# Order of the hi and lo products, and their waits, in the first weight chunk of each stage and in the output projections

A Trainium2 kernel in raw Bass, reviewed for correctness before it was run.

## The reference

~~~python
import math
import jax, jax.numpy as jnp
from jax import lax
import numpy as np
D_MODEL = 1024
BATCH = 1
SEQ = 256
DEPTH = 2
N_MIXERS = 2
D_FF = 2816
HG_HEADS = 8
HG_KEY = D_MODEL // HG_HEADS
HG_VAL = D_MODEL // HG_HEADS
HG_CHUNK = 64
FOX_HEADS = 16
FOX_HEAD_DIM = D_MODEL // FOX_HEADS
Q_BLOCK = 128
N_HG_LAYERS = (DEPTH + 1) // 2
N_FOX_LAYERS = DEPTH // 2
EPS = 1e-6
MASK_VALUE = -1e30
MIN_GATE = 1e-30
def rmsnorm(x, g):
    x32 = x.astype(jnp.float32)
    y = x32 * lax.rsqrt(jnp.mean(x32 * x32, axis=-1, keepdims=True) + EPS)
    return (y * g.astype(jnp.float32)).astype(x.dtype)
def swiglu(h, w_in, w_out):
    gate, up = jnp.split(h @ w_in, 2, axis=-1)
    return (jax.nn.silu(gate) * up) @ w_out
def hgrn2_mixer(h, w_in, lb, out_norm_g, w_out):
    B, T, _ = h.shape
    C = HG_CHUNK
    n = T // C
    q, z_f, i, g = jnp.split(h @ w_in, 4, axis=-1)
    z32 = z_f.astype(jnp.float32)
    lb = lb.astype(jnp.float32)
    f = lb + (1.0 - lb) * jax.nn.sigmoid(z32)
    log_f = jnp.log(jnp.maximum(f, MIN_GATE))
    k = (1.0 - lb) * jax.nn.sigmoid(-z32)
    q = jax.nn.silu(q.astype(jnp.float32))
    v = i.astype(jnp.float32)
    def to_chunks(a, d):
        return a.reshape(B, n, C, HG_HEADS, d).transpose(1, 0, 3, 2, 4)
    qc, kc, lfc = to_chunks(q, HG_KEY), to_chunks(k, HG_KEY), to_chunks(log_f, HG_KEY)
    vc = to_chunks(v, HG_VAL)
    causal = jnp.tril(jnp.ones((C, C), dtype=bool))[:, :, None]
    def step(S, inp):
        qb, kb, vb, lb_c = inp
        b = jnp.cumsum(lb_c, axis=2)
        o_inter = jnp.einsum('bhtk,bhkv->bhtv', qb * jnp.exp(b), S)
        diff = b[:, :, :, None, :] - b[:, :, None, :, :]
        decay = jnp.where(causal, jnp.exp(jnp.where(causal, diff, 0.0)), 0.0)
        scores = jnp.einsum('bhtk,bhtsk,bhsk->bhts', qb, decay, kb)
        o_intra = jnp.einsum('bhts,bhsv->bhtv', scores, vb)
        b_last = b[:, :, -1:, :]
        k_dec = kb * jnp.exp(b_last - b)
        S_new = jnp.exp(b_last[:, :, 0, :])[..., None] * S + jnp.einsum('bhsk,bhsv->bhkv', k_dec, vb)
        return S_new, o_inter + o_intra
    S0 = jnp.zeros((B, HG_HEADS, HG_KEY, HG_VAL), jnp.float32)
    _, o = lax.scan(step, S0, (qc, kc, vc, lfc))
    o = o.transpose(1, 0, 3, 2, 4).reshape(B, T, HG_HEADS, HG_VAL)
    o = rmsnorm(o, out_norm_g).reshape(B, T, D_MODEL)
    o = o * jax.nn.silu(g.astype(jnp.float32))
    return o.astype(h.dtype) @ w_out
def fox_mixer(h, w_in, b_f, q_norm_g, k_norm_g, w_out):
    B, T, _ = h.shape
    H, Dh = FOX_HEADS, FOX_HEAD_DIM
    nb = T // Q_BLOCK
    D = D_MODEL
    proj = h @ w_in
    q, k, v, g, z_f = jnp.split(proj, [D, 2 * D, 3 * D, 4 * D], axis=-1)
    q = rmsnorm(q.reshape(B, T, H, Dh), q_norm_g).transpose(0, 2, 1, 3)
    k = rmsnorm(k.reshape(B, T, H, Dh), k_norm_g).transpose(0, 2, 1, 3)
    v = v.reshape(B, T, H, Dh).transpose(0, 2, 1, 3)
    log_f = jax.nn.log_sigmoid(z_f.astype(jnp.float32) + b_f.astype(jnp.float32))
    c = jnp.cumsum(log_f, axis=1).transpose(0, 2, 1)
    qb = q.reshape(B, H, nb, Q_BLOCK, Dh).transpose(2, 0, 1, 3, 4)
    cq = c.reshape(B, H, nb, Q_BLOCK).transpose(2, 0, 1, 3)
    scale = 1.0 / math.sqrt(Dh)
    key_pos = jnp.arange(T)
    def block(args):
        qi, cqi, start = args
        s = jnp.einsum('bhqd,bhkd->bhqk', qi, k).astype(jnp.float32) * scale
        s = s + cqi[..., None] - c[:, :, None, :]
        qpos = start + jnp.arange(Q_BLOCK)
        s = jnp.where(key_pos[None, :] <= qpos[:, None], s, MASK_VALUE)
        p = jax.nn.softmax(s, axis=-1)
        return jnp.einsum('bhqk,bhkd->bhqd', p.astype(v.dtype), v)
    o = lax.map(block, (qb, cq, jnp.arange(nb) * Q_BLOCK))
    o = o.transpose(1, 0, 3, 2, 4).reshape(B, T, D)
    o = o * jax.nn.sigmoid(g)
    return o @ w_out
def first_inputs(seed: int = 0) -> dict:
    key = jax.random.key(seed)
    ks = jax.random.split(key, 16)
    f32 = jnp.float32
    D = D_MODEL
    def w(k, shape, fan_in):
        return jax.random.normal(k, shape, f32) * (fan_in ** -0.5)
    return {
        "x": jax.random.normal(ks[0], (BATCH, SEQ, D), f32),
        "norm_g": 1.0 + 0.05 * jax.random.normal(ks[1], (DEPTH, 3, D), f32),
        "ffn_w_in": w(ks[2], (DEPTH, 2, D, 2 * D_FF), D),
        "ffn_w_out": w(ks[3], (DEPTH, 2, D_FF, D), D_FF),
        "hg_w_in": w(ks[4], (N_HG_LAYERS, D, 4 * D), D),
        "hg_lb_logits": 0.5 * jax.random.normal(ks[5], (N_HG_LAYERS, HG_HEADS * HG_KEY), f32),
        "hg_out_norm_g": 1.0 + 0.05 * jax.random.normal(ks[6], (N_HG_LAYERS, HG_VAL), f32),
        "hg_w_out": w(ks[7], (N_HG_LAYERS, D, D), D),
        "fox_w_in": w(ks[8], (N_FOX_LAYERS, D, 4 * D + FOX_HEADS), D),
        "fox_b_f": 2.0 + 0.5 * jax.random.normal(ks[9], (N_FOX_LAYERS, FOX_HEADS), f32),
        "fox_q_norm_g": 1.0 + 0.05 * jax.random.normal(ks[10], (N_FOX_LAYERS, FOX_HEAD_DIM), f32),
        "fox_k_norm_g": 1.0 + 0.05 * jax.random.normal(ks[11], (N_FOX_LAYERS, FOX_HEAD_DIM), f32),
        "fox_w_out": w(ks[12], (N_FOX_LAYERS, D, D), D),
    }
def first_block(x, norm_g, ffn_w_in, ffn_w_out, hg_w_in, hg_lb_logits, hg_out_norm_g, hg_w_out,
              fox_w_in, fox_b_f, fox_q_norm_g, fox_k_norm_g, fox_w_out):
    p = jax.nn.softmax(hg_lb_logits.astype(jnp.float32), axis=0)
    lbs = jnp.cumsum(p, axis=0) - p[0]
    for layer in range(DEPTH):
        j = layer // N_MIXERS
        x = x + 0.5 * swiglu(rmsnorm(x, norm_g[layer, 0]), ffn_w_in[layer, 0], ffn_w_out[layer, 0])
        hn = rmsnorm(x, norm_g[layer, 1])
        if layer % N_MIXERS == 0:
            x = x + hgrn2_mixer(hn, hg_w_in[j], lbs[j], hg_out_norm_g[j], hg_w_out[j])
        else:
            x = x + fox_mixer(hn, fox_w_in[j], fox_b_f[j], fox_q_norm_g[j], fox_k_norm_g[j], fox_w_out[j])
        x = x + 0.5 * swiglu(rmsnorm(x, norm_g[layer, 2]), ffn_w_in[layer, 1], ffn_w_out[layer, 1])
    return x
DEPTH_2 = 1
CHUNK = 64
SB_HEADS = 8
SB_HEAD_DIM = 64
SB_WIDTH = SB_HEADS * SB_HEAD_DIM
DA_HEADS = 4
DA_HEAD_DIM = 64
DA_V_DIM = 2 * DA_HEAD_DIM
DA_QK_WIDTH = DA_HEADS * 2 * DA_HEAD_DIM
DA_V_WIDTH = DA_HEADS * DA_V_DIM
N_SUB = 3
NEG = -1e30
IN_SIZES = (SB_WIDTH, SB_WIDTH, SB_WIDTH, DA_QK_WIDTH, DA_QK_WIDTH, DA_V_WIDTH, D_MODEL, D_MODEL)
IN_WIDTH = sum(IN_SIZES)
IN_SPLITS = tuple(int(v) for v in np.cumsum(IN_SIZES)[:-1])
def rms_norm(x, g):
    x32 = x.astype(jnp.float32)
    y = x32 * lax.rsqrt(jnp.mean(x32 * x32, axis=-1, keepdims=True) + EPS)
    return (y * g.astype(jnp.float32)).astype(x.dtype)
def swiglu_2(u, w_gate, w_up, w_down):
    return (jax.nn.silu(u @ w_gate) * (u @ w_up)) @ w_down
def to_blocks(t):
    b, h, s, d = t.shape
    return t.reshape(b, h, s // Q_BLOCK, Q_BLOCK, d).transpose(2, 0, 1, 3, 4)
def from_blocks(t):
    nb, b, h, qb, d = t.shape
    return t.transpose(1, 2, 0, 3, 4).reshape(b, h, nb * qb, d)
def stick_breaking_attention(q, k, v):
    s_len = q.shape[2]
    scale = 1.0 / math.sqrt(q.shape[-1])
    spos = jnp.arange(s_len)
    tpos = spos.reshape(s_len // Q_BLOCK, Q_BLOCK)
    def block(args):
        qi, ti = args
        z = jnp.einsum('bhqd,bhkd->bhqk', qi, k).astype(jnp.float32) * scale
        before = spos[None, :] < ti[:, None]
        log_fail = jnp.where(before, jax.nn.log_sigmoid(-z), 0.0)
        later = lax.cumsum(log_fail, axis=3, reverse=True) - log_fail
        w = jnp.where(before, jnp.exp(jax.nn.log_sigmoid(z) + later), 0.0)
        return jnp.einsum('bhqk,bhkd->bhqd', w.astype(v.dtype), v)
    return from_blocks(lax.map(block, (to_blocks(q), tpos)))
def differential_attention(q1, q2, k1, k2, v, lam):
    s_len = q1.shape[2]
    n_heads = q1.shape[1]
    scale = 1.0 / math.sqrt(q1.shape[-1])
    slopes = jnp.asarray(2.0 ** (-8.0 * (np.arange(n_heads) + 1) / n_heads), dtype=jnp.float32)
    spos = jnp.arange(s_len)
    tpos = spos.reshape(s_len // Q_BLOCK, Q_BLOCK)
    def block(args):
        qi1, qi2, ti = args
        allowed = (spos[None, :] // CHUNK) <= (ti[:, None] // CHUNK)
        dist = jnp.abs(ti[:, None] - spos[None, :]).astype(jnp.float32)
        bias = -slopes[:, None, None] * dist
        s1 = jnp.einsum('bhqd,bhkd->bhqk', qi1, k1).astype(jnp.float32) * scale + bias
        s2 = jnp.einsum('bhqd,bhkd->bhqk', qi2, k2).astype(jnp.float32) * scale + bias
        p = (jax.nn.softmax(jnp.where(allowed, s1, NEG), axis=-1)
             - lam * jax.nn.softmax(jnp.where(allowed, s2, NEG), axis=-1))
        return jnp.einsum('bhqk,bhkd->bhqd', p.astype(v.dtype), v)
    return from_blocks(lax.map(block, (to_blocks(q1), to_blocks(q2), tpos)))
def token_mixer(u, w_in, lq1, lk1, lq2, lk2, subln, w_branch_sb, w_branch_da, w_out, lambda_init):
    b, s, _ = u.shape
    proj = u @ w_in
    qa, ka, va, qd, kd, vd, ga, gd = jnp.split(proj, IN_SPLITS, axis=-1)
    def heads(t, h):
        return t.reshape(b, s, h, -1).transpose(0, 2, 1, 3)
    ya = stick_breaking_attention(heads(qa, SB_HEADS), heads(ka, SB_HEADS), heads(va, SB_HEADS))
    ya = ya.transpose(0, 2, 1, 3).reshape(b, s, SB_WIDTH)
    qd = qd.reshape(b, s, DA_HEADS, 2, DA_HEAD_DIM).transpose(0, 2, 3, 1, 4)
    kd = kd.reshape(b, s, DA_HEADS, 2, DA_HEAD_DIM).transpose(0, 2, 3, 1, 4)
    f32 = jnp.float32
    lam = (jnp.exp(jnp.sum(lq1.astype(f32) * lk1.astype(f32)))
           - jnp.exp(jnp.sum(lq2.astype(f32) * lk2.astype(f32))) + lambda_init)
    yd = differential_attention(qd[:, :, 0], qd[:, :, 1], kd[:, :, 0], kd[:, :, 1],
                                heads(vd, DA_HEADS), lam)
    yd = rms_norm(yd, subln) * (1.0 - lambda_init)
    yd = yd.transpose(0, 2, 1, 3).reshape(b, s, DA_V_WIDTH)
    merged = jax.nn.sigmoid(ga) * (ya @ w_branch_sb) + jax.nn.sigmoid(gd) * (yd @ w_branch_da)
    return merged @ w_out
def second_inputs(seed: int = 0) -> dict:
    key = jax.random.key(seed)
    ks = jax.random.split(key, 24)
    f32 = jnp.float32
    def dense(k, shape, fan_in):
        return jax.random.normal(k, shape, f32) * fan_in ** -0.5
    L, D, F = DEPTH_2, D_MODEL, D_FF
    return {
        "x": jax.random.normal(ks[0], (BATCH, SEQ, D), f32),
        "c": jax.random.normal(ks[1], (BATCH, D), f32),
        "w_ada": dense(ks[2], (L, D, N_SUB * 3 * D), D),
        "b_ada": 0.01 * jax.random.normal(ks[3], (L, N_SUB * 3 * D), f32),
        "norm_pre": 1.0 + 0.05 * jax.random.normal(ks[4], (L, N_SUB, D), f32),
        "norm_post": 1.0 + 0.05 * jax.random.normal(ks[5], (L, N_SUB, D), f32),
        "ffn1_w_gate": dense(ks[6], (L, D, F), D),
        "ffn1_w_up": dense(ks[7], (L, D, F), D),
        "ffn1_w_down": dense(ks[8], (L, F, D), F),
        "w_in": dense(ks[9], (L, D, IN_WIDTH), D),
        "da_lambda_q1": 0.1 * jax.random.normal(ks[10], (L, DA_HEAD_DIM), f32),
        "da_lambda_k1": 0.1 * jax.random.normal(ks[11], (L, DA_HEAD_DIM), f32),
        "da_lambda_q2": 0.1 * jax.random.normal(ks[12], (L, DA_HEAD_DIM), f32),
        "da_lambda_k2": 0.1 * jax.random.normal(ks[13], (L, DA_HEAD_DIM), f32),
        "da_subln": 1.0 + 0.05 * jax.random.normal(ks[14], (L, DA_V_DIM), f32),
        "w_branch_sb": dense(ks[15], (L, SB_WIDTH, D), SB_WIDTH),
        "w_branch_da": dense(ks[16], (L, DA_V_WIDTH, D), DA_V_WIDTH),
        "w_out": dense(ks[17], (L, D, D), D),
        "ffn2_w_gate": dense(ks[18], (L, D, F), D),
        "ffn2_w_up": dense(ks[19], (L, D, F), D),
        "ffn2_w_down": dense(ks[20], (L, F, D), F),
    }
def second_block(x, c, w_ada, b_ada, norm_pre, norm_post, ffn1_w_gate, ffn1_w_up, ffn1_w_down,
              w_in, da_lambda_q1, da_lambda_k1, da_lambda_q2, da_lambda_k2, da_subln,
              w_branch_sb, w_branch_da, w_out, ffn2_w_gate, ffn2_w_up, ffn2_w_down):
    b = x.shape[0]
    h = x
    for l in range(DEPTH_2):
        lambda_init = 0.8 - 0.6 * math.exp(-0.3 * l)
        mod = (jax.nn.silu(c) @ w_ada[l] + b_ada[l]).reshape(b, N_SUB, 3, D_MODEL)
        def sublayer(h, i, fn, resid_w):
            shift = mod[:, i, 0, None, :]
            scale = mod[:, i, 1, None, :]
            gate = mod[:, i, 2, None, :]
            u = rms_norm(h, norm_pre[l, i]) * (1.0 + scale) + shift
            return h + resid_w * gate * rms_norm(fn(u), norm_post[l, i])
        h = sublayer(h, 0, lambda u: swiglu_2(u, ffn1_w_gate[l], ffn1_w_up[l], ffn1_w_down[l]), 0.5)
        h = sublayer(h, 1, lambda u: token_mixer(u, w_in[l], da_lambda_q1[l], da_lambda_k1[l],
                                                 da_lambda_q2[l], da_lambda_k2[l], da_subln[l],
                                                 w_branch_sb[l], w_branch_da[l], w_out[l],
                                                 lambda_init), 1.0)
        h = sublayer(h, 2, lambda u: swiglu_2(u, ffn2_w_gate[l], ffn2_w_up[l], ffn2_w_down[l]), 0.5)
    return h
def setup_inputs(seed=0):
    out = dict(first_inputs(seed))
    for name, value in second_inputs(seed + 1).items():
        if name != "x":
            out[name + "_2"] = value
    return out
def reference(
    x, norm_g, ffn_w_in, ffn_w_out, hg_w_in, hg_lb_logits, hg_out_norm_g, hg_w_out, fox_w_in,
    fox_b_f, fox_q_norm_g, fox_k_norm_g, fox_w_out, c_2, w_ada_2, b_ada_2, norm_pre_2,
    norm_post_2, ffn1_w_gate_2, ffn1_w_up_2, ffn1_w_down_2, w_in_2, da_lambda_q1_2,
    da_lambda_k1_2, da_lambda_q2_2, da_lambda_k2_2, da_subln_2, w_branch_sb_2, w_branch_da_2,
    w_out_2, ffn2_w_gate_2, ffn2_w_up_2, ffn2_w_down_2,
):
    x = first_block(
        x, norm_g, ffn_w_in, ffn_w_out, hg_w_in, hg_lb_logits, hg_out_norm_g, hg_w_out,
        fox_w_in, fox_b_f, fox_q_norm_g, fox_k_norm_g, fox_w_out,
    )
    return second_block(
        x, c_2, w_ada_2, b_ada_2, norm_pre_2, norm_post_2, ffn1_w_gate_2, ffn1_w_up_2,
        ffn1_w_down_2, w_in_2, da_lambda_q1_2, da_lambda_k1_2, da_lambda_q2_2, da_lambda_k2_2,
        da_subln_2, w_branch_sb_2, w_branch_da_2, w_out_2, ffn2_w_gate_2, ffn2_w_up_2,
        ffn2_w_down_2,
    )
_drawn_inputs = setup_inputs
def setup_inputs(seed=0):
    import zlib
    import numpy as np
    out = dict(_drawn_inputs(seed))
    spreads = {}
    factors = {'fox_q_norm_g': 7.245,
     'fox_k_norm_g': 8.0,
     'b_ada_2': 4.715,
     'da_lambda_q1_2': 40.574,
     'da_lambda_k1_2': 64.0,
     'da_lambda_q2_2': 2.96,
     'da_subln_2': 12.908}
    for name, (base, spread) in spreads.items():
        noise = np.random.default_rng([zlib.crc32(name.encode()), seed]).standard_normal(out[name].shape)
        drawn = base * np.exp(spread * noise) if base else spread * noise
        out[name] = __import__('jax').numpy.asarray(drawn.astype(out[name].dtype))
    for name, factor in factors.items():
        out[name] = (out[name] * factor).astype(out[name].dtype)
    return out
~~~

## The kernel before

This version passed the check below.

Parts that the change does not touch are left out, as marked.

~~~python
import math
from contextlib import ExitStack
import numpy as np
import concourse.bass as bass
import concourse.mybir as mybir
from concourse.alu_op_type import AluOpType as ALU
F32 = mybir.dt.float32
F32R = mybir.dt.float32r
U8 = mybir.dt.uint8
ACT = mybir.ActivationFunctionType
AX_X = mybir.AxisListType.X
P = 128
T = 256
TILES = T // P
D = 1024
KD = D // P
F = 2816
FC = 256
NF = F // FC
COLS = 512
HALF = D // COLS
SLOT = 4 * COLS
SLOTS = 4
EPS = 1e-6
HG_H = 8
FOX_H, FOX_D = 16, 64
SB_H, SB_D = 8, 64
DA_H, DA_D, DA_V = 4, 64, 128
CHUNK = 64
LAMBDA_INIT = 0.8 - 0.6 * math.exp(-0.3 * 0)
NEG = -1e30
MIN_GATE = 1e-30
LN_LOW = 2.0 ** -40
LN_SCALE = 2.0 ** 64
RESID = (0.5, 1.0, 0.5)
ADA_W = 3 * D
ADA_U = 128
ADA_N = ADA_W // ADA_U
FOX_IN = 4 * D + FOX_H
TM_IN = 5120
UP_BANK, HT_BANK, SMALL_BANK = 4, 6, 7
CONSTS = ("ident", "ones", "cum", "neg_suffix", "neg_ones", "before", "before_add", "no_mask", "causal_add")
LEVELS = (0, 1, 2, 4, 8, 16, 32, 64)
LEVEL_AT = (0,) + tuple(P + (P // 2) * n for n in range(len(LEVELS)))
HG_ORDER = (1, 0, 2, 3)
# ... lines 46 to 69 left out
class Stage:
    def __init__(self, kind, chunks, filled, seen, name, turned=None, norm=None):
        self.kind, self.chunks, self.filled = kind, chunks, tuple(filled)
        self.ffn, self.kept = seen["ffn"], seen["kept"]
# ... lines 74 to 118 left out
def build(nc, a, out):
# ... lines 120 to 122 left out
    with ctx:
        def sb(name, shape, dtype=F32):
            return ctx.enter_context(nc.sbuf_tensor(name, shape, dtype))
        def sem(name):
            return ctx.enter_context(nc.semaphore(name))
# ... lines 128 to 152 left out
        ps = ctx.enter_context(nc.psum_tensor("ps", [P, 8, COLS], F32))
        C = {n: consts[:, i * P:(i + 1) * P] for i, n in enumerate(CONSTS)}
        causal_wide = consts[:, 7 * P:9 * P]
        ident = C["ident"]
        ROWS_A = 116
# ... lines 158 to 227 left out
        hi_ready = [sem(f"hi_ready{s}") for s in range(SLOTS)]
        lo_ready = [sem(f"lo_ready{s}") for s in range(SLOTS)]
        split_used = [sem(f"split_used{s}") for s in range(SLOTS)]
        x_loaded = [sem("x_loaded0"), sem("x_loaded1")]
        ident_loaded, rows_loaded, consts_loaded = sem("ident_loaded"), sem("rows_loaded"), sem("consts_loaded")
# ... lines 233 to 242 left out
        src_ready = sem("src_ready")
        turned = sem("turned")
        actT_hi_ready, actT_ready = sem("actT_hi_ready"), sem("actT_ready")
        up0_done = sem("up0_done")
        gate_ready, hidden_ready = sem("gate_ready"), sem("hidden_ready")
# ... lines 248 to 281 left out
        def tiled(w):
            return w.rearrange("(k p) n -> p k n", p=P)
        ffn_w = []
        for layer, i in ((0, 0), (0, 1), (1, 0), (1, 1)):
# ... lines 286 to 293 left out
        w_ada = tiled(a["w_ada_2"][0])
        def acc(half, t):
            return ps[:, HALF * t + half, :]
        def turned_bank(b):
            return ps[:, b, :].rearrange("p (k t) -> p k t", k=4), slice(4 * (b % 2), 4 * (b % 2) + 4), \
                slice((b // 2) * P, (b // 2 + 1) * P)
        def result_done(engine, st, t):
            if t == 0:
                engine.wait_ge(result0_done, st.result + 1)
            else:
                engine.wait_ge(split_used[3], st.filled[3] + (2 if st.kind == "ffn" else 1))
        def first_slot(st, c):
            if isinstance(c, int) and c < 2:
                return ((0, st.filled[0]), (3, st.filled[3]))[c]
            return 0, st.filled[0] + c - 1
        following = {id(st): nxt for st, nxt in zip(stages, stages[1:] + [None])}
        def fox_head(g, hh):
            return 8 * (g // 2) + 2 * hh + g % 2
        block = ctx.enter_context(nc.Block())
        @block.sync
        def _(sp):
            def free(s, n):
                if positive(n):
                    sp.wait_ge(lo_ready[s], n)
            def up_weights(st, c):
                w_gate, w_up, _ = ffn_w[st.ffn]
# ... lines 320 to 331 left out
            def proj_pair(st, i):
                for s in range(SLOTS):
                    c, k = 2 * (HG_ORDER[i] if st.name == "hg_in" else i) + s // 2, 4 * (s % 2)
                    free(s, st.filled[s] + i)
                    to = raw[:, s, :].rearrange("p (k n) -> p k n", k=4)
                    for part in range(2):
                        ks = slice(k + 2 * part, k + 2 * part + 2)
                        nc.sync.dma_start(to[:, 2 * part:2 * part + 2, :],
                                          proj_w[st.name][:, ks, bass.ds(c * COLS, COLS)]).then_inc(raw_loaded[s], 16)
            def load_x(t):
                nc.sync.dma_start(x[:, t, :], a["x"][0, t * P:(t + 1) * P, :]).then_inc(x_loaded[t], 16)
            load_x(0)
            for st in stages:
# ... lines 345 to 356 left out
                elif st.kind == "branch":
                    for s in range(SLOTS):
                        free(s, st.filled[s])
                        to = raw[:, s, :].rearrange("p (k n) -> p k n", k=4)
                        n = slice(COLS * (s // 2), COLS * (s // 2) + COLS)
                        for part in range(2):
                            ks = slice(2 * part, 2 * part + 2)
                            nc.sync.dma_start(to[:, ks, :], branch_w[s % 2][:, ks, n]).then_inc(raw_loaded[s], 16)
                else:
# ... lines 366 to 377 left out
        def _(pool):
            step = InOrder(pool, pool_step)
            nc.gpsimd.memset(eps_col, EPS).then_inc(eps_ready, 1)
            def split_lo(s, n):
                pool.wait_ge(hi_ready[s], n + 1)
                nc.gpsimd.tensor_tensor(w_lo[:, s, :], raw[:, s, :], w_hi[:, s, :].bitcast(F32), ALU.subtract)\
                    .then_inc(lo_ready[s], 1)
            def split_gate_weights(st):
                for s in (2, 3):
# ... lines 387 to 391 left out
            nc.gpsimd.memset(hg_sc_flat, 0.0).then_inc(hg_zeroed, 1)
            pool.wait_ge(turned, 4 * (by_name["hg_out"].turned + 1))
            pool.wait_ge(c_ready, 1)
            def ada_load(piece, u, s):
                nc.gpsimd.dma_start(ada_raw[:, s, :, :], w_ada[:, :, bass.ds(piece * ADA_W + u * ADA_U, ADA_U)])\
                    .then_inc(ada_loaded[s], 16)
            def ada_unit(piece, i, s):
# ... lines 399 to 401 left out
                pool.wait_ge(ada_loaded[s], 16 * (piece * (ADA_N // 2) + i + 1))
                nc.gpsimd.tensor_tensor(r, r, c_silu[:, :].unsqueeze(2).to_broadcast([P, KD, ADA_U]), ALU.mult)\
                    .then_inc(ada_scaled, 1)
                pool.wait_ge(ada_scaled, n + 1)
# ... lines 406 to 418 left out
                    split_gate_weights(by_name["fox_in"])
                with pool.Fori(0, ADA_N // 2 - 1) as i:
                    for s in range(2):
                        ada_unit(piece, i, s)
                        ada_load(piece, 2 * i + 2 + s, s)
                for s in range(2):
                    ada_unit(piece, ADA_N // 2 - 1, s)
            pool.wait_ge(ada_reduced, 3)
            nc.gpsimd.dma_start(tm_bias.rearrange("p h n -> p (h n)"), a["da_bias"]).then_inc(bias_loaded, 16)
            split_gate_weights(by_name["tm_in"])
            for s in (0, 2, 1, 3):
                split_lo(s, by_name["branch"].filled[s])
            for s in (0, 1):
                split_lo(s, by_name["tm_out"].filled[s])
        @block.tensor
        def _(pe):
            def three(to, hi, lo, whi, wlo, start, stop):
                nc.tensor.matmul(to, hi, whi, start=start, stop=False, skip_group_check=True)
                nc.tensor.matmul(to, hi, wlo, start=False, stop=False, skip_group_check=True)
                return nc.tensor.matmul(to, lo, whi, start=False, stop=stop, skip_group_check=True)
            def turn_tile(st, src, t):
                pe.wait_ge(src_ready, 2 * st.turned + t + 1)
                for k in range(KD):
                    last = nc.tensor.transpose(ps[:, 2 * t + k // 4, (k % 4) * P:(k % 4 + 1) * P],
                                               src[:, t, k * P:(k + 1) * P], ident)
                    if k % 4 == 3:
                        last.then_inc(turned, 1)
            def turn_next(st, t):
                nxt = following[id(st)]
                if nxt is not None and nxt.norm is not None:
                    turn_tile(nxt, xn, t)
            def tile_product(st, to, b, t, between=None):
                tok = slice(t * P, (t + 1) * P)
                for k in range(KD):
                    s, w = 2 * b + k // 4, slice((k % 4) * COLS, (k % 4 + 1) * COLS)
                    if k == KD - 2 and between is not None:
                        between()
                    if k % 4 == 0:
                        pe.wait_ge(actT_ready, 4 * st.turned + 2 * t + k // 4 + 1)
                        pe.wait_ge(lo_ready[s], st.filled[s] + 1)
                    last = three(to, actT_hi[:, k, tok], actT_lo[:, k, tok], w_hi[:, s, w], w_lo[:, s, w],
                                 k == 0, k == KD - 1)
                    if k % 4 == 3 and t == TILES - 1:
                        last.then_inc(split_used[s], 1)
                return last
            def first_chunk(st, banks, tile0_done):
                tile_product(st, banks[0], 0, 0, lambda: turn_tile(st, xn, 1)).then_inc(tile0_done, 1)
                tile_product(st, banks[1], 0, 1)
            def after_first_chunk(st):
                if st.norm == 0:
                    turn_vectors()
                if st.norm >= 6:
                    gate_wide_row(st.norm - 6)
            def after_second_chunk(st):
                if st.norm >= 6:
                    pe.wait_ge(gate_row_ready, st.norm - 6 + 1)
                if st.norm in (3, 4, 6):
                    ada_reduce({3: 0, 4: 1, 6: 2}[st.norm])
            def ffn(st):
                filled, n = st.filled, st.ffn * NF
                def up(c, s):
                    slot, fills = (1, filled[1] + c) if s else first_slot(st, c)
                    pe.wait_ge(lo_ready[slot], fills + 1)
                    for t in range(TILES):
                        if s == 0:
                            pe.wait_ge(hidden_ready, 2 * (n + c) - 1 + t)
                        for kk in range(4):
                            k = 4 * s + kk
                            w = slice(kk * COLS, (kk + 1) * COLS)
                            tok = slice(t * P, (t + 1) * P)
                            last = three(ps[:, UP_BANK + t, :], actT_hi[:, k, tok], actT_lo[:, k, tok],
                                         w_hi[:, slot, w], w_lo[:, slot, w], k == 0, k == KD - 1)
                        if s == 1 and t == 0:
                            last.then_inc(up0_done, 1)
                    last.then_inc(split_used[slot], 1)
                def turn_hidden(c):
                    pe.wait_ge(hidden_ready, 2 * (n + c + 1))
                    for f in range(2):
                        for t in range(TILES):
                            last = nc.tensor.transpose(ps[:, HT_BANK, f * T + t * P:f * T + (t + 1) * P],
                                                       hidden[:, t, f * P:(f + 1) * P], ident)
                    last.then_inc(hT_turned, 1)
                def turn_hidden_tile(c, t):
                    pe.wait_ge(hidden_ready, 2 * (n + c) + t + 1)
                    for f in range(2):
                        last = nc.tensor.transpose(ps[:, HT_BANK + t, f * P:(f + 1) * P], hidden[:, t, f * P:(f + 1) * P],
                                                   ident)
                    last.then_inc(hT_turned, 1)
                def down(c, start):
                    pe.wait_ge(hT_ready, st.ffn * (NF - 1) + c + 1)
                    pe.wait_ge(lo_ready[2], filled[2] + c + 1)
                    for f in range(2):
                        for t in range(TILES):
                            last = down_half(2, f, t, start and f == 0)
                    last.then_inc(split_used[2], 1)
                def down_half(s, f, t, start=False, stop=False, hi=hT_hi, lo=hT_lo, at=0):
                    tok = slice((t - at) * P, (t - at + 1) * P)
                    for half in range(HALF):
                        w = slice(f * D + half * COLS, f * D + (half + 1) * COLS)
                        last = three(acc(half, t), hi[:, f, tok], lo[:, f, tok], w_hi[:, s, w], w_lo[:, s, w], start, stop)
                    return last
                if n:
                    pe.wait_ge(hidden_ready, 2 * n)
# ... lines 522 to 530 left out
                with pe.Fori(2, NF - 1) as c:
                    up(c, 0)
                    turn_hidden(c - 1)
                    up(c, 1)
                    down(c - 1, False)
                up(NF - 1, 0)
                turn_hidden(NF - 2)
                up(NF - 1, 1)
                pe.wait_ge(hT_ready, (st.ffn + 1) * (NF - 1))
                turn_hidden_tile(NF - 1, 0)
                pe.wait_ge(lo_ready[2], filled[2] + NF - 1)
                pe.wait_ge(lo_ready[3], filled[3] + 2)
                for t in range(TILES):
                    for f in range(2):
# ... lines 545 to 547 left out
                    else:
                        last.then_inc(split_used[2], 1)
                    pe.wait_ge(hT_last_ready, 2 * st.ffn + t + 1)
                    for f in range(2):
                        last = down_half(3, f, t, stop=f == 1, hi=hT_last_hi, lo=hT_last_lo, at=t)
                    last.then_inc(split_used[3] if t else result0_done, 1)
                turn_next(st, 0)
            def chunk(st, i, b):
                filled = st.filled
                if not (isinstance(i, int) and i == 0):
                    pe.wait_ge(kept0, st.kept + 2 * i + b - 1)
                    pe.wait_ge(kept1, st.kept + 2 * i + b - 1)
                for s in (2 * b, 2 * b + 1):
                    pe.wait_ge(lo_ready[s], filled[s] + i + 1)
                    for t in range(TILES):
                        tok = slice(t * P, (t + 1) * P)
                        for kk in range(4):
                            k = 4 * (s % 2) + kk
                            w = slice(kk * COLS, (kk + 1) * COLS)
                            last = three(acc(b, t), actT_hi[:, k, tok], actT_lo[:, k, tok],
                                         w_hi[:, s, w], w_lo[:, s, w], k == 0, k == KD - 1)
                        if s % 2 and t == 0:
                            last.then_inc(proj0_done, 1)
                    last.then_inc(split_used[s], 1)
            def proj(st):
                first_chunk(st, [acc(0, t) for t in range(TILES)], proj0_done)
                after_first_chunk(st)
                chunk(st, 0, 1)
                after_second_chunk(st)
                with pe.Fori(1, st.chunks // 2 - 1) as i:
                    chunk(st, i, 0)
                    chunk(st, i, 1)
            def gate_part(st, b, half, t, to):
                s, n = 2 * b + half, st.chunks // 2
                tok = slice(t * P, (t + 1) * P)
                pe.wait_ge(lo_ready[s], st.filled[s] + n)
                for kk in range(4):
                    k, w = 4 * half + kk, slice(kk * COLS, (kk + 1) * COLS)
                    last = three(to, actT_hi[:, k, tok], actT_lo[:, k, tok], w_hi[:, s, w], w_lo[:, s, w],
                                 k == 0, k == KD - 1)
                if t == TILES - 1:
                    last.then_inc(split_used[s], 1)
                elif half:
                    last.then_inc(gates0_done, 1)
            def gate_chunk(st, b):
                for half in range(2):
                    for t in range(TILES):
                        gate_part(st, b, half, t, acc(b, t))
            def out_proj(st, src):
                if st.name != "hg_out":
                    turn_tile(st, src, 0)
                tile_product(st, acc(0, 0), 0, 0, lambda: turn_tile(st, src, 1))
                tile_product(st, acc(1, 0), 1, 0).then_inc(result0_done, 1)
                tile_product(st, acc(0, 1), 0, 1)
                turn_next(st, 0)
                tile_product(st, acc(1, 1), 1, 1)
            def wait_kept(st):
                pe.wait_ge(kept0, st.kept + st.chunks - 2)
                pe.wait_ge(kept1, st.kept + st.chunks - 2)
            def ada_reduce(piece):
                pe.wait_ge(ada_summed, ADA_N * (piece + 1))
                if piece:
                    pe.wait_ge(mod_ready, piece)
                for u in range(ADA_N):
                    last = nc.tensor.matmul(ps[:, SMALL_BANK, u:u + 1], ada_acc[:, u * P:(u + 1) * P],
                                            C["ones"][:, 0:1], start=True, stop=True)
                last.then_inc(ada_reduced, 1)
            def gate_wide_row(i):
                pe.wait_ge(diag_ready, i + 1)
                for k in range(KD):
                    last = nc.tensor.matmul(ps[:, HT_BANK + k // 4, (k % 4) * P:(k % 4 + 1) * P], C["ones"],
                                            gate_diag[:, k, :], start=True, stop=True)
                last.then_inc(gate_wide, 1)
            def hgrn(st):
                def turn(src, kind):
                    for t in range(TILES):
                        for h in range(HG_H):
                            last = nc.tensor.transpose(ps[:, 4 + 2 * t + h // 4, (h % 4) * P:(h % 4 + 1) * P],
                                                       src[:, t, h * P:(h + 1) * P], ident)
                            if h % 4 == 3:
                                last.then_inc(hg_turned, 1)
                def unit(c, t, between=None):
                    i, b = c // 2, c % 2
                    tok = slice(t * P, (t + 1) * P)
                    pe.wait_ge((kept0, kept1)[t], st.kept + c - 1)
                    for s in (2 * b, 2 * b + 1):
                        pe.wait_ge(lo_ready[s], st.filled[s] + i + 1)
                        if s % 2 and between is not None:
                            between()
                        for kk in range(4):
                            k, w = 4 * (s % 2) + kk, slice(kk * COLS, (kk + 1) * COLS)
                            last = three(acc(b, t), actT_hi[:, k, tok], actT_lo[:, k, tok],
                                         w_hi[:, s, w], w_lo[:, s, w], k == 0, k == KD - 1)
                        if t:
                            last.then_inc(split_used[s], 1)
                    if t == 0:
                        last.then_inc(proj0_done if c < st.chunks - 2 else gates0_done, 1)
                def tile(r, t, h):
                    return r[:, t, h * P:(h + 1) * P]
                def score(n):
                    if n == 0:
# ... lines 649 to 674 left out
                def weigh(t):
# ... lines 676 to 678 left out
                    for h in range(HG_H):
# ... lines 680 to 682 left out
                        if t:
                            last = nc.tensor.matmul(to, hg_cross[:, h, :], v[0], start=False, stop=True)
                    last.then_inc(hg_out, 1)
                first_chunk(st, [acc(0, t) for t in range(TILES)], proj0_done)
                chunk(st, 0, 1)
                chunk(st, 1, 0)
# ... lines 689 to 714 left out
                unit(7, 0)
                unit(7, 1, lambda: turn_tile(by_name["hg_out"], hg_o, 0))
            def fox(st):
                wait_kept(st)
# ... lines 719 to 721 left out
                for t in range(TILES):
                    to = ps[:, SMALL_BANK, t * FOX_H:(t + 1) * FOX_H]
                    tok = slice(t * P, (t + 1) * P)
                    for k in range(KD):
                        three(to, actT_hi[:, k, tok], actT_lo[:, k, tok], zf_hi[:, k, :], zf_lo[:, k, :], k == 0, False)
                    last = nc.tensor.matmul(to, C["ones"][0:1, :], fox_b, start=False, stop=True,
                                            skip_group_check=True)
                last.then_inc(fx_z, 1)
                gate_chunk(st, 0)
                pe.wait_ge(fx_lf, 4)
                to = ps[:, HT_BANK, 0:T]
                nc.tensor.matmul(to[:, 0:P], f_lf[:, 0, :], C["cum"], start=True, stop=True)
                nc.tensor.matmul(to[:, P:T], f_lf[:, 0, :], C["ones"], start=True, stop=False)
                nc.tensor.matmul(to[:, P:T], f_lf[:, 1, :], C["cum"], start=False, stop=True).then_inc(fx_c, 1)
                for half in range(2):
                    gate_part(st, 1, half, 0, acc(1, 0))
                pe.wait_ge(fx_negc_ready, 2)
                for kind in (1, 0):
                    if kind == 0:
                        pe.wait_ge(fx_gate, 3)
                    for k in range(KD):
                        for t in range(TILES):
                            pe.wait_ge(fx_normed, t + 1)
# ... lines 745 to 751 left out
                def score(g):
                    if g:
                        pe.wait_ge(fx_max, g)
                    for hh in range(4):
# ... lines 756 to 758 left out
                        for qb, to in ((0, ps[:, 0, hh * P:(hh + 1) * P]),
                                       (1, ps[:, 1 + hh // 2, (hh % 2) * T:(hh % 2 + 1) * T])):
                            keys = slice(0, (qb + 1) * P)
                            nc.tensor.matmul(to, fx_qT[rows, h // 2, qb * P:(qb + 1) * P], fx_kT[rows, h // 2, keys],
                                             start=True, stop=False, skip_group_check=True)
                            last = nc.tensor.matmul(to, sel, fx_negc[rows, keys], start=False, stop=True,
                                                    skip_group_check=True)
                    last.then_inc(fx_scored, 1)
                def turn_p(g):
# ... lines 768 to 780 left out
                def weigh(g):
# ... lines 782 to 786 left out
                    for hh in range(4):
# ... lines 788 to 790 left out
                        to = [ps[:, 6 + g % 2, t * T + hh * FOX_D:t * T + (hh + 1) * FOX_D] for t in range(TILES)]
                        nc.tensor.matmul(to[0], b[0], v[0], start=True, stop=True, skip_group_check=True)
                        nc.tensor.matmul(to[1], b[1], v[0], start=True, stop=False, skip_group_check=True)
                        last = nc.tensor.matmul(to[1], b[2], v[1], start=False, stop=True, skip_group_check=True)
                    last.then_inc(fx_pv, 1)
                score(0)
                for half in range(2):
                    gate_part(st, 1, half, 1, acc(1, 1))
                score(1)
                for g in range(4):
# ... lines 801 to 804 left out
            def token_mixer(st):
# ... lines 806 to 820 left out
                def sb_scores(j):
                    if j >= 2:
                        pe.wait_ge(sb_w, 2 * (j - 1))
                    for hh in range(2):
                        rows = slice(64 * hh, 64 * hh + 64)
                        z = ps[:, 2 * (j % 2) + hh, :]
                        nc.tensor.matmul(z[:, 0:T], tm_kaT[rows, j, 0:P], tm_qaT[rows, j, :], start=True, stop=False,
                                         skip_group_check=True)
                        last = nc.tensor.matmul(z[:, T:T + P], tm_kaT[rows, j, P:T], tm_qaT[rows, j, P:T],
                                                start=False, stop=False, skip_group_check=True)
                    last.then_inc(sb_z, 1)
                def sb_suffix(j):
                    pe.wait_ge(sb_soft, j + 1)
                    soft = region(tm_r[2 * (j % 2) + 1], 2, P + T)
                    for hh in range(2):
                        z = ps[:, 2 * (j % 2) + hh, :]
                        for to, m, k in ((slice(0, T), "neg_suffix", slice(0, T)), (slice(P, T), "neg_ones", slice(T, T + P)),
                                         (slice(T, T + P), "neg_suffix", slice(T, T + P))):
                            last = nc.tensor.matmul(z[:, to], C[m], soft[:, hh, k], start=False, stop=m != "neg_ones",
                                                    skip_group_check=True)
                    last.then_inc(sb_sum, 1)
# ... lines 842 to 891 left out
                def da_weigh(h):
# ... lines 893 to 897 left out
                    nc.tensor.matmul(to[1], pT[:, 1, :], v[0], start=True, stop=False)
                    nc.tensor.matmul(to[1], pT[:, 2, :], v[1], start=False, stop=True).then_inc(da_y, 1)
                pe.wait_ge(sb_w, 2 * 4)
                da_scores(0)
# ... lines 902 to 916 left out
            def branch_part(st, n, half):
                s = 2 * half + n
                pe.wait_ge(lo_ready[s], st.filled[s] + 1)
                for t in range(TILES):
                    tok = slice(t * P, (t + 1) * P)
                    for kk in range(4):
                        k, w = 4 * n + kk, slice(kk * COLS, (kk + 1) * COLS)
                        last = three(ps[:, 4 * n + 2 * half + t, :], actT_hi[:, k, tok], actT_lo[:, k, tok],
                                     w_hi[:, s, w], w_lo[:, s, w], kk == 0, kk == 3)
                last.then_inc(split_used[s], 1)
            def branch(st):
                branch_part(st, 0, 1)
# ... lines 929 to 956 left out
        def _(act):
            step = InOrder(act, act_step)
            def split_hi(s, n):
                act.wait_ge(raw_loaded[s], 32 * (n + 1))
                if positive(n):
                    act.wait_ge(split_used[s], n)
                nc.scalar.copy(w_hi[:, s, :], raw[:, s, :]).then_inc(hi_ready[s], 1)
            def turn(st, b):
                act.wait_ge(turned, 4 * st.turned + b + 1)
                src, ks, tok = turned_bank(b)
                if st.name == "hg_out":
# ... lines 968 to 970 left out
                else:
                    for kk in range(4):
# ... lines 973 to 976 left out
                        else:
# ... lines 978 to 980 left out
                            last = nc.scalar.activation(actT_hi[:, k, tok], src[:, kk, :], ACT.Identity,
                                                        bias=modc[:, i, 0, k:k + 1], scale=mod_scale[:, i, k:k + 1])
                last.then_inc(actT_hi_ready, 1)
            def norm(st, t):
                n = st.norm
# ... lines 986 to 1037 left out
            def ffn(st):
# ... lines 1039 to 1042 left out
                def silu(c):
                    act.wait_ge(up0_done, n + c + 1)
                    nc.scalar.activation(gate[:, 0, :], ps[:, UP_BANK, 0:FC], ACT.Silu).then_inc(gate_ready, 1)
                    act.wait_ge(split_used[1], filled[1] + c + 1)
                    nc.scalar.activation(gate[:, 1, :], ps[:, UP_BANK + 1, 0:FC], ACT.Silu).then_inc(gate_ready, 1)
                silu(0)
# ... lines 1049 to 1075 left out
            def proj(st, keep):
                filled = st.filled
                def pair(i):
                    for b in range(2):
                        for s in ((2, 3), (0, 1))[b]:
                            split_hi(s, filled[s] + i + b)
                        act.wait_ge(proj0_done, st.kept + 2 * i + b + 1)
                        nc.scalar.copy(keep[:, 0, bass.ds((2 * i + b) * COLS, COLS)], acc(b, 0)).then_inc(kept0, 1)
                        if isinstance(i, int) and b == 0:
                            wide(st)
# ... lines 1086 to 1091 left out
            def gates(st, b, t, keep, func, bank, ready):
                if t == 0:
                    act.wait_ge(gates0_done, 2 * ("hg_in", "fox_in", "tm_in").index(st.name) + b + 1)
                else:
                    act.wait_ge(split_used[2 * b + 1], st.filled[2 * b + 1] + st.chunks // 2)
                at = (st.chunks - 2 + b) * COLS
                nc.scalar.activation(keep[:, t, at:at + COLS], bank(b, t), func).then_inc(ready, 1)
            def hgrn(st):
# ... lines 1100 to 1102 left out
                def keep(c):
                    act.wait_ge(proj0_done, st.kept + c + 1)
                    nc.scalar.copy(hg_kept(c, 0), acc(c % 2, 0)).then_inc(kept0, 1)
                def gate(c, t):
                    b = c % 2
                    if t == 0:
                        act.wait_ge(gates0_done, b + 1)
                    else:
                        act.wait_ge(split_used[2 * b + 1], st.filled[2 * b + 1] + st.chunks // 2)
                    nc.scalar.activation(hg_g[:, t, b * COLS:(b + 1) * COLS], acc(b, t), ACT.Silu).then_inc(hg_gate, 1)
                nxt = following[id(st)]
                weights(1)
# ... lines 1115 to 1329 left out
        def _(dve):
            step = InOrder(dve, dve_step)
            def split_lo(s, n):
                dve.wait_ge(hi_ready[s], n + 1)
                nc.vector.tensor_tensor(w_lo[:, s, :], raw[:, s, :], w_hi[:, s, :].bitcast(F32), ALU.subtract)\
                    .then_inc(lo_ready[s], 1)
            def turn(st, b):
                dve.wait_ge(actT_hi_ready, 4 * st.turned + b + 1)
                src, ks, tok = turned_bank(b)
                lo, hi = actT_lo[:, ks, tok], actT_hi[:, ks, tok].bitcast(F32)
# ... lines 1340 to 1349 left out
                else:
                    i = st.norm - 6
                    if b >= 2:
                        dve.wait_ge(actT_ready, 4 * st.turned + b - 1)
                    whole = modulated[:, b % 2, :].rearrange("p (k t) -> p k t", k=4)
                    for kk in range(4):
# ... lines 1356 to 1359 left out
                    last = nc.vector.tensor_tensor(lo, whole, hi, ALU.subtract)
                last.then_inc(actT_ready, 1)
            def norm(st, t):
                dve.wait_ge(stds, 2 * st.norm + t + 1)
                step(nc.vector.reciprocal(n_rstd[:, t:t + 1], n_std[:, t:t + 1]))
                nc.vector.tensor_scalar(xn[:, t, :], x[:, t, :], n_rstd[:, t:t + 1], None, ALU.mult).then_inc(src_ready, 1)
            def diagonal_gate(st):
                if st.norm >= 6:
                    i = st.norm - 6
                    dve.wait_ge(mod_ready, i + 1)
                    dve.wait_ge(actT_ready, 4 * st.turned + 4)
                    nc.vector.tensor_tensor(gate_diag, ident.unsqueeze(1).to_broadcast([P, KD, P]),
                                            mod_gate[:, i, :].unsqueeze(2).to_broadcast([P, KD, P]), ALU.mult)\
# ... lines 1373 to 1385 left out
            def residual(st, t):
# ... lines 1387 to 1396 left out
                else:
# ... lines 1398 to 1403 left out
                    step.wait()
                    nc.vector.tensor_tensor(x[:, t, :], x[:, t, :], xn[:, t, :], ALU.add).then_inc(x_ready, 1)
            def second_chunk(st):
                if st.kind == "ffn":
# ... lines 1408 to 1474 left out
            def proj(st, keep):
                filled = st.filled
                def pair(i):
                    for b in range(2):
                        for s in ((2, 3), (0, 1))[b]:
                            split_lo(s, filled[s] + i + b)
                        dve.wait_ge(split_used[2 * b + 1], filled[2 * b + 1] + i + 1)
                        nc.vector.tensor_copy(keep[:, 1, bass.ds((2 * i + b) * COLS, COLS)], acc(b, 1)).then_inc(kept1, 1)
                pair(0)
                modulation(st)
                with dve.Fori(1, st.chunks // 2 - 1) as i:
                    pair(i)
            def hgrn(st):
# ... lines 1488 to 1490 left out
                def keep(c):
                    s = 2 * (c % 2) + 1
                    dve.wait_ge(split_used[s], st.filled[s] + c // 2 + 1)
                    nc.vector.tensor_copy(hg_kept(c, 1), acc(c % 2, 1)).then_inc(kept1, 1)
                def spread(v, h):
                    return v.unsqueeze(2).to_broadcast([P, D // (2 * h), h])
# ... lines 1497 to 1604 left out
            def fox(st):
# ... lines 1606 to 1631 left out
                for b in range(4):
                    dve.wait_ge(fx_turned, b + 1)
                    nc.vector.tensor_scalar(fx_kT[:, 2 * b:2 * b + 2, :], ps[:, 4 + b, :].rearrange("p (k t) -> p k t", k=2),
                                            k_g_col, None, ALU.mult).then_inc(fx_kT_ready, 1)
                def masked_max(g):
                    s = fx_s[g % 2]
# ... lines 1638 to 1651 left out
                    step.wait()
                    nc.vector.tensor_scalar(f_nmax[:, 8 * g:8 * g + 8], m, -1.0, None, ALU.mult).then_inc(fx_max, 1)
                nxt = following[id(st)]
                masked_max(0)
# ... lines 1656 to 1687 left out
            def token_mixer(st):
                dve.wait_ge(lam_wide, 1)
                nc.vector.tensor_scalar(neg_lam_col, ps[:, SMALL_BANK, 0:1], -1.0, None, ALU.mult).then_inc(lam_ready, 1)
                for n, to in ((1, tm_kaT), (3, tm_kdT)):
                    dve.wait_ge(tm_turned, n + 1)
# ... lines 1693 to 1714 left out
                for b in range(2):
                    dve.wait_ge(ya_hi, b + 1)
                    nc.vector.tensor_tensor(actT_lo[:, 2 * b:2 * b + 2, :], ps[:, 4 + b, :].rearrange("p (k t) -> p k t", k=2),
                                            actT_hi[:, 2 * b:2 * b + 2, :].bitcast(F32), ALU.subtract).then_inc(ya_ready, 1)
                def biased_max(h):
                    b = 2 * (h % 2)
# ... lines 1721 to 1728 left out
                    step.wait()
                    nc.vector.tensor_scalar(d_nmax[:, h, :], d_max[:, h, :], -1.0, None, ALU.mult).then_inc(da_max, 1)
                def difference(h):
                    p = region(tm_r[2 * (h % 2)], 2, P + T)
# ... lines 1733 to 1765 left out
            def branch(st):
                dve.wait_ge(tm_gates, 2)
                for half in range(HALF):
                    for s in (2 * half, 2 * half + 1):
                        dve.wait_ge(split_used[s], st.filled[s] + 1)
                    for t in range(TILES):
                        at = half * COLS
# ... lines 1773 to 1830 left out
INPUTS = ("x", "norm_g", "ffn_w_in", "ffn_w_out", "hg_w_in", "hg_lb_logits", "hg_out_norm_g", "hg_w_out", "fox_w_in",
# ... lines 1832 to 1835 left out
def kernel(**inputs):
# ... lines 1837 to 1841 left out
    dram = {name: nc.dram_tensor(f"{name}_dram", v.shape, mybir.dt.from_np(v.dtype), kind="ExternalInput").ap()
            for name, v in arrays.items()}
    out = nc.dram_tensor("out_dram", (1, T, D), F32, kind="ExternalOutput").ap()
# ... lines 1845 to 1848 left out
~~~

## The change

The TensorEngine multiplies split operands: a rounded part and a remainder of both activations and weights. The new `rounded_first` issues the eight products per half that need only the rounded activations as soon as ScalarE has written `actT_hi`, and waits for VectorE's remainder `actT_lo` only before the last four. This hides the time VectorE needs for the remainder behind matmuls. It replaces `tile_product` in `first_chunk` and in the first column half of `out_proj`.

~~~diff
--- before.py
+++ after.py
@@ -460,11 +460,32 @@
                                  k == 0, k == KD - 1)
                     if k % 4 == 3 and t == TILES - 1:
                         last.then_inc(split_used[s], 1)
                 return last
+            def rounded_first(st, to, b, t, between=None):
+                tok = slice(t * P, (t + 1) * P)
+                for half in range(2):
+                    s = 2 * b + half
+                    pe.wait_ge(actT_hi_ready, 4 * st.turned + 2 * t + half + 1)
+                    pe.wait_ge(lo_ready[s], st.filled[s] + 1)
+                    for kk in range(4):
+                        k, w = 4 * half + kk, slice(kk * COLS, (kk + 1) * COLS)
+                        for part in (w_hi, w_lo):
+                            nc.tensor.matmul(to, actT_hi[:, k, tok], part[:, s, w], start=k == 0 and part is w_hi, stop=False,
+                                             skip_group_check=True)
+                    if half and between is not None:
+                        between()
+                    pe.wait_ge(actT_ready, 4 * st.turned + 2 * t + half + 1)
+                    for kk in range(4):
+                        k, w = 4 * half + kk, slice(kk * COLS, (kk + 1) * COLS)
+                        last = nc.tensor.matmul(to, actT_lo[:, k, tok], w_hi[:, s, w], start=False, stop=k == KD - 1,
+                                                skip_group_check=True)
+                    if t == TILES - 1:
+                        last.then_inc(split_used[s], 1)
+                return last
             def first_chunk(st, banks, tile0_done):
-                tile_product(st, banks[0], 0, 0, lambda: turn_tile(st, xn, 1)).then_inc(tile0_done, 1)
-                tile_product(st, banks[1], 0, 1)
+                rounded_first(st, banks[0], 0, 0, lambda: turn_tile(st, xn, 1)).then_inc(tile0_done, 1)
+                rounded_first(st, banks[1], 0, 1)
             def after_first_chunk(st):
                 if st.norm == 0:
                     turn_vectors()
                 if st.norm >= 6:
@@ -595,11 +616,11 @@
                         gate_part(st, b, half, t, acc(b, t))
             def out_proj(st, src):
                 if st.name != "hg_out":
                     turn_tile(st, src, 0)
-                tile_product(st, acc(0, 0), 0, 0, lambda: turn_tile(st, src, 1))
+                rounded_first(st, acc(0, 0), 0, 0, lambda: turn_tile(st, src, 1))
                 tile_product(st, acc(1, 0), 1, 0).then_inc(result0_done, 1)
-                tile_product(st, acc(0, 1), 0, 1)
+                rounded_first(st, acc(0, 1), 0, 1)
                 turn_next(st, 0)
                 tile_product(st, acc(1, 1), 1, 1)
             def wait_kept(st):
                 pe.wait_ge(kept0, st.kept + st.chunks - 2)
~~~

## The check

The check is the build for the chip, then a run in the instruction-level simulator with its race detector on. The run must end, and the outputs must be finite and agree with the reference within bounds. The ways it can end:

A. it passes
B. a data race: two accesses to the same memory (SBUF, PSUM or DRAM) that nothing orders, a PSUM bank conflict among them
C. a semaphore race: a wait that different increments can meet, or an increment or clear that is not ordered with a wait and can change what the wait sees
D. deadlock or hang: instructions wait on each other for ever, whether the build finds the cycle, the simulator stops, or the run times out
E. NaN or inf turns up in an output or on the way
F. wrong values: finite, but they differ from the reference by more than the check allows
G. a read of memory that was never written or still holds another tile's data, or an access out of bounds
H. the build refuses the kernel: no space, an operand or instruction that the hardware rules do not allow, or a check of the builder such as low-precision accumulation
I. the chip stops the program with an error

## The review, before the run

**PSUM banks 0 and 2 (highest risk).** `turn_tile` transposes into `ps[:, 2 * t + k // 4, ...]`, so tile 0 lies in banks 0 and 1 and tile 1 in banks 2 and 3. `acc(half, t)` is `ps[:, HALF * t + half, :]` with HALF = 2. So `acc(0, 0)` is bank 0 and `acc(0, 1)` is bank 2, the banks that hold the transposed activations.

Each turned bank has two readers. ScalarE reads it to write `actT_hi` and increments `actT_hi_ready`. VectorE then waits with `dve.wait_ge(actT_hi_ready, 4 * st.turned + b + 1)`, takes the same `turned_bank(b)`, forms the remainder and increments `actT_ready`. The visible `turn` code fetches `src` from PSUM; the lines that read it are partly left out.

The old `tile_product` waited for `actT_ready` at 4u + 2t + 1 (u = `st.turned`) before its first matmul. That wait had two jobs that `actT_hi_ready` does not do: `actT_lo` is written, and VectorE has finished with the bank about to be overwritten.

The new code waits only for `actT_hi_ready` at 4u + 2t + 1, then issues a matmul with `start=k == 0 and part is w_hi` over all 512 columns of `to`. For t = 0, b = 0, the increment that releases VectorE to read bank 0 is the same one that releases TensorE to overwrite it. The wait on `actT_ready` comes after eight matmuls into the bank. Tile 1 repeats this in bank 2 at 4u + 3.

**Could another wait order them?** The only other wait before the first matmul is `lo_ready[s]`. It helps if VectorE performs that weight split after its turn. `proj` on VectorE splits slots 2, 3 and then the second fill of 0, 1, so the first fill of 0 and 1 is done elsewhere, probably ahead of the norm. For `tm_out` the question is closed: the Pool engine does `split_lo(s, by_name["tm_out"].filled[s])` for slots 0 and 1, and this says nothing of VectorE's progress on the turned bank.

**Which calls are exposed.** `proj` and `hgrn` pass `[acc(0, t) for t in range(TILES)]`; `out_proj` passes `acc(0, 0)` and `acc(0, 1)`. Each is exposed in at least one stage. The FFN call's banks are left out; `silu` reads `UP_BANK`, so they are presumably banks 4 and 5, where early start is harmless. The first FFN should survive and the first projection is the likely place of failure.

**Consequence.** The Trainium skill's PSUM page says that a TensorE write and a VectorE read in one bank and quadrant at once collide, with an error and wrong data. Here the bytes themselves overlap as well, so `actT_lo` could become a partial product minus `actT_hi`. The race detector should object before the comparison does.

**Checked and safe:**
- `acc(1, 0)` and `acc(1, 1)` still go through `tile_product` or `chunk`, after waits that cover banks 1 and 3.
- `between` still runs once; `turn_tile` writes banks 2 and 3 behind its own `src_ready` wait.
- `actT_hi_ready` gets one increment per turned bank, four per stage, and the thresholds match those VectorE uses.
- `split_used[s]` is still incremented once per slot, at t = 1, on the last matmul that reads it.
- Reads of `actT_lo` follow `actT_ready` at 4u + 2t + half + 1.
- No wait cycle: ScalarE and VectorE need nothing from these matmuls to finish tile 0's turn, and `turn_tile(…, 1)` does not sit behind a tile 1 wait.
- One `start` per group, `stop` at k = 7 on the lo product; the 24 products are the same set in another order, so rounding differences are tiny.
- Shapes, slices and dtypes equal those in `three`.

**Least trust:** the first `part is w_hi` matmul in `rounded_first` when `to` is bank 0 or 2.

Chances: A 6%, B 86%, C 1%, D 1%, E 1%, F 4%, G 0.5%, H 0.3%, I 0.2%.

Forecast: B.

## The result

The version failed with a data race.

~~~text
PsumBankConflict: PSUM bank conflict (core 0): PE WRITE(ps) and the earlier DVE READ(ps) both use PSUM bank 0, partitions 0-31, and nothing orders them: the earlier instruction is DVE instruction #116 and engine PE is only synchronized with DVE instructions through #109. Two engines may not access one 2048-byte PSUM bank within the same 32-partition quadrant at the same time, reads included and whether or not their bytes overlap (here partitions 0-127 on DVE and 0-127 on PE): the bank is one single-ported RAM per partition and the hardware does not arbitrate. On trn2 the NEFF runs to completion and NRT reports TRAINIUM_NC_ERROR_TYPE_PSUM_COLLISION (NRT_EXEC_COMPLETED_WITH_ERR, code 1004), a colliding read can return corrupted data and a colliding Activation or DVE write is mostly dropped; measured for every pairing of a PE write, an Activation read or write and a DVE read or write in one block, clean across quadrants and across banks. Order the two with a semaphore wait, or put them on different banks. (neuron-cc's scheduler fences such pairs, in a pass concourse does not run; Tile serializes the accesses to each PSUM bank.)
Prior Instruction I-7229 : DVE TensorScalarPtr out=[dt.float32r@actT_lo_set+768:[[2048, 128], [1, 128]]] in=[dt.float32@ps_set+384:[[4096, 128], [1, 128]], dt.float32@cols_set+11:[[192, 128], [1, 1]], dt.float32@actT_hi_set+768:[[2048, 128], [1, 128]]] op0=AluOpType.mult reverse0=False op1=AluOpType.subtract reverse1=False apply_transpose=False is_tensor_scalar_addr=False is_scalar_tensor_tensor=True is_tensor_tensor_scan=False negate_second_output=False  update:S[actT_ready]++1
Current Instruction I-1431 :  PE Matmult wait:S[lo_ready0]>=11 out=[dt.float32@ps_set:[[4096, 128], [1, 512]]] in=[dt.float32r@w_hi_set:[[8192, 128], [1, 512]], dt.float32r@actT_hi_set:[[2048, 128], [1, 128]]] start_tensor_calc=True stop_tensor_calc=False tile_size=(128, 128) tile_position=(0, 0) 
~~~

## The repair

A later version passed the same check. Against the failing version:

~~~diff
--- before.py
+++ after.py
@@ -459,18 +459,20 @@
                     last = three(to, actT_hi[:, k, tok], actT_lo[:, k, tok], w_hi[:, s, w], w_lo[:, s, w],
                                  k == 0, k == KD - 1)
                     if k % 4 == 3 and t == TILES - 1:
                         last.then_inc(split_used[s], 1)
                 return last
             def rounded_first(st, to, b, t, between=None):
                 tok = slice(t * P, (t + 1) * P)
                 for half in range(2):
                     s = 2 * b + half
+                    if half == 0 and st.kind != "ffn":
+                        pe.wait_ge(actT_ready, 4 * st.turned + 2 * t + 1)
                     pe.wait_ge(actT_hi_ready, 4 * st.turned + 2 * t + half + 1)
                     pe.wait_ge(lo_ready[s], st.filled[s] + 1)
                     for kk in range(4):
                         k, w = 4 * half + kk, slice(kk * COLS, (kk + 1) * COLS)
                         for part in (w_hi, w_lo):
                             nc.tensor.matmul(to, actT_hi[:, k, tok], part[:, s, w], start=k == 0 and part is w_hi, stop=False,
                                              skip_group_check=True)
                     if half and between is not None:
                         between()
~~~

## Why

**The fault.** The banks that hold the transposed activations are also the banks that the first products accumulate into. `turn_tile` transposes tile t into `ps[:, 2 * t + k // 4, ...]`. `acc(half, t)` is `ps[:, HALF * t + half, :]`, so `acc(0, 0)` is bank 0 and `acc(0, 1)` is bank 2.

Each turned bank is read twice. ScalarE reads it to write `actT_hi` and increments `actT_hi_ready`. VectorE waits for that increment, reads the same bank to form `actT_lo`, and increments `actT_ready`. Only the second increment means that the bank is free.

The old `tile_product` waited for `actT_ready` before its first matmul. `rounded_first` replaced this with `pe.wait_ge(actT_hi_ready, 4 * st.turned + 2 * t + half + 1)` and moved the `actT_ready` wait behind the eight products that use only `actT_hi`. That is early enough for the data in `actT_lo`, but too late for the bank.

**The message, counted out.** The PE instruction has `start_tensor_calc=True`, operands at offset 0 of `w_hi_set` and `actT_hi_set`, and an output of 512 columns at offset 0 of `ps`. It is the first matmul of `rounded_first` with t = 0, half = 0, kk = 0, part `w_hi`.

Its wait is `lo_ready0>=11`, so `st.filled[0]` is 10. By `first_slot`, an FFN stage fills slot 0 for c = 0 and for c = 2 to 10, which is 10 fills. If the fill counts start at 0, this is the second stage, the first projection. The first FFN got through.

The DVE instruction reads `ps_set+384`, 128 columns, and writes `actT_lo_set+768`. With T = 256, offset 768 is k = 3 of tile 0, the last quarter of bank 0. It carries `update:S[actT_ready]++1`, the very increment that TensorE no longer awaited before its first matmul. TensorE is synchronized with VectorE only through #109, and this read is #116. So the `lo_ready` wait did not cover it.

**The repair.** The two added lines make TensorE wait for `actT_ready` at 4 * turned + 2t + 1 before half 0, unless the stage is an FFN. For t = 0 that is the increment of the quoted VectorE instruction. For t = 1 it is the one for bank 2. The wait therefore orders the last VectorE read of the bank before the first write, which is a cure and not a silenced check.

Half 1 needs no such line. Its activations were turned into bank 1 or 3, and `to` stays bank 0 or 2, so its products with `actT_hi` may still run ahead of `actT_ready`. On half 0 of a projection the `actT_hi_ready` wait is now redundant, and the overlap there is given up.

The condition `st.kind != "ffn"` does not remove the fault; it keeps the early start where the repaired version passed with it. The later lines of the diff are unchanged context.

**Not settled.** The banks of the FFN call are left out; that they are `UP_BANK` and the next is an inference. The run stopped at the first conflict, so the same fault at bank 2 and in `out_proj` is inferred from the printed code, parts of which are left out (not run). Whether values would have come out wrong is not shown.

## On a chip

The harm would be real wherever the two accesses overlap in time: the Trainium skill's PSUM page records that a TensorE write and a VectorE read in one bank and quadrant raise `PSUM_COLLISION` (status 1004), and that the colliding read mostly returns wrong data. By the code the matmul also overwrites the very columns VectorE may have yet to read, so `actT_lo` could be wrong even without a same-cycle collision; no chip run is shown.

## The review in hindsight

The review was right, and the deciding step was to ask what the old `actT_ready` wait had done besides guarding `actT_lo`. It mapped `turn_tile` and `acc` to the same bank numbers and found that "the same one that releases TensorE to overwrite it" also releases VectorE to read it.

It then asked whether `lo_ready[s]` could order the two by accident. For the first projection it could only say that the first fill of slots 0 and 1 was split "probably ahead of the norm", since those lines are left out. The message does not show where that split stood against the norm, but it shows that the wait did not cover the read: after it TensorE was still at VectorE #109, short of #116.

Its forecast that the first FFN would survive and that the first projection would fail agrees with the count behind `lo_ready0>=11`. It also named the exact matmul, the first `part is w_hi` product into bank 0, as the place of least trust.

## What to carry to other kernels

When a wait is moved later or replaced by an earlier signal, list everything the old wait ordered. A semaphore that says a result is ready often also says that its producer has finished reading a buffer.

If an accumulator bank earlier held a matmul's or transpose's output, the first `start` matmul into it must be ordered after every reader of the old contents in the 32-partition quadrants it writes, on each engine, not just the first. Compare bank numbers through each helper, here `acc` and `turn_tile`, because the same function can be safe with one caller's banks and racy with another's.
